# A change to a kernel

A Trainium2 kernel in raw Bass. Each change is traced through the code before it is run; then its result is given, and at the end why.

## The inputs

From the reference program:

~~~python
D_MODEL = 1024
BATCH = 1
SEQ = 512
DEPTH = 1
F32 = jnp.float32
EPS = 1e-6
MEM_LEN = 256
GRID_W = 64
CONV_W = 3
ML_HEADS = 4
ML_HEAD_DIM = 128
ML_WIDTH = ML_HEADS * ML_HEAD_DIM
ML_CHUNK = 64
NA_HEADS = 8
NA_HEAD_DIM = 64
NA_WIDTH = NA_HEADS * NA_HEAD_DIM
NA_WIN_ROWS_MAX = 8
NA_WIN_COLS = 16
XA_HEADS = 4
XA_HEAD_DIM = 128
XA_WIDTH = XA_HEADS * XA_HEAD_DIM
N_BRANCHES = 3
D_FF = 2816
IN_SPLITS = (ML_WIDTH, ML_WIDTH, ML_WIDTH, ML_WIDTH, 4 * ML_HEADS, 3 * NA_WIDTH, XA_WIDTH, N_BRANCHES * D_MODEL)
IN_WIDTH = sum(IN_SPLITS)
NEG_INIT = -1e30
DEPTH_2 = 2
N_A = DEPTH_2 // 2
N_B = DEPTH_2 - N_A
N_HEADS = 16
HEAD_DIM = D_MODEL // N_HEADS
Q_BLOCK = 128
_drawn_inputs = setup_inputs
def setup_inputs(seed=0):
    out = dict(first_inputs(seed))
    for name, value in second_inputs(seed + 1).items():
        if name != "x":
            out[name + "_2"] = value
    return out
def setup_inputs(seed=0):
    import zlib
    import numpy as np
    out = dict(_drawn_inputs(seed))
    spreads = {}
    factors = {'b_ml_igate': 8.0,
     'b_ml_conv': 7.156,
     'ml_norm_g': 2.826,
     'na_rpb': 5.397,
     'mem_norm_g': 8.0,
     'b_merge_gate': 8.0,
     'b_ffn_conv': 4.186,
     'attn_norm_2': 3.394,
     'ffn_norm_2': 5.395,
     'kv_norm_2': 28.728,
     'k_norm_2': 32.707,
     'q_norm_2': 27.253}
    for name, (base, spread) in spreads.items():
        noise = np.random.default_rng([zlib.crc32(name.encode()), seed]).standard_normal(out[name].shape)
        drawn = base * np.exp(spread * noise) if base else spread * noise
        out[name] = __import__('jax').numpy.asarray(drawn.astype(out[name].dtype))
    for name, factor in factors.items():
        out[name] = (out[name] * factor).astype(out[name].dtype)
    return out
~~~

## The kernel

This version passes the check below. Parts that the changes do not touch are left out, as marked.

~~~python
import numpy as np
import concourse.bass as bass
from concourse import mybir
F32 = mybir.dt.float32
F32R = mybir.dt.float32r
ALU = mybir.AluOpType
ACT = mybir.ActivationFunctionType
AX = mybir.AxisListType
P = 128
D = 1024
KB = D // P
S = 512
TB = S // P
M = 256
MB = M // P
F = 2816
FB = F // P
NSLOT = 4
UW = KB * P
EPS = 1e-6
NEG = -1e30
ML_H, XA_H, FA_PAIRS, NA_PAIRS = 4, 4, 8, 4
ROWS, GRID = 8, 64
QC, KC = P // ROWS, M // ROWS
KEY0 = (0, 64, 192, 256)
VAR = (0, 1, 1, 2)
VCH = 7
DOWN_KC = (8, 7, 7)
_COLS = [("mix_g", KB), ("mem_g", KB), ("mlc0", 8), ("mlc1", 8), ("mlc2", 8), ("mlb", 8), ("mlg", 4),
# ... lines 30 to 33 left out
COL, NCOL = {}, 0
# ... lines 35 to 37 left out
SLOTS = []
# ... lines 39 to 56 left out
def finishing(st):
    if not st or st[0] not in ("ml", "end") or st[1] == 0:
        return ()
    return (st[2],) if st[0] == "ml" else ((0, 1), (2,), (), (3,))[st[2]]
UNITS = [u for u, _ in SLOTS if u is not None]
UIDX = {u: n for n, u in enumerate(UNITS)}
NATT = len(UNITS)
BIAS_AFTER = {("naq", 0): 0, ("naq", 1): 1, ("naq", 3): 2, ("mlq", 0): 3}
STEPS = [s for _, s in SLOTS if s is not None and s[0] in ("xa", "na")]
SIDX = {s: n for n, s in enumerate(STEPS)}
LEV = {}
VEV = {}
VSRC = {}
EXTRA = []
GATE_T = [_un for _un, _ in SLOTS].index(("gate", 0))
# ... lines 72 to 74 left out
    if _prev is not None and _prev[0] in ("memv", "nav", "mlv"):
# ... lines 76 to 89 left out
U, O = {}, {}
# ... lines 91 to 93 left out
    U[_n], O[_n] = _u, _o
    _u, _o = _u + _nu, _o + _no
UM, OM = U["merge"] - 8, O["merge"] - 8
FA_L = 7
_o = O["fa"] + FA_L * FA_PAIRS
for _n, _nu, _no in (("bout", 8, 8), ("up2", 44, 44), ("down2", 24, 8)):
    U[_n], O[_n] = _u, _o
    _u, _o = _u + _nu, _o + _no
NUNITS = _u
HALF = ("mlq", "mlk", "mlo", "mg")
SPL = {"mem": 0, "x": 8, "out": 16, "down0": 24, "aout": 32, "down1": 40, "bout": 48}
NORM = {"mem": 0, "x": 1, "out": 2, "down0": 3, "aout": 4, "down1": 5, "bout": 6}
def two_blocks(nc, A, out):
    base = (nc.sbuf_base + 63) // 64 * 64
    top = [base]
    def fixed(name, shape, dt=F32):
        t = nc.alloc_sbuf_tensor_at(name, shape, dt, offset=top[0])
        n = 4
        for d in shape[1:]:
            n *= d
        top[0] += (n + 31) // 32 * 32
        return t
    X = fixed("X", [P, KB, S])
    XH = fixed("XH", [P, KB, S], F32R)
    XL = fixed("XL", [P, KB, S], F32R)
    RAW = fixed("RAW", [P, NSLOT, UW])
    WH = fixed("WH", [P, NSLOT, UW], F32R)
    WL = fixed("WL", [P, NSLOT, UW], F32R)
    R = fixed("R", [P, S])
    RM = fixed("RM", [P, M])
    SS = fixed("SS", [P, S])
    SQ = fixed("SQ", [P, S])
    TA = fixed("TA", [P, S])
    TC = fixed("TC", [P, S])
    TD = fixed("TD", [P, S])
    TE = fixed("TE", [P, S])
    ONES = fixed("ONES", [P, P])
    BLK = fixed("BLK", [P, P])
    IDN = fixed("IDN", [P, P])
    LO = fixed("LO", [P, P])
    UP = fixed("UP", [P, P])
    PAR = fixed("PAR", [P, NCOL])
    HB = fixed("HB", [P, 24])
    UT = fixed("UT", [P, TB, 64])
    EPSC = fixed("EPSC", [P, 2])
    GE = fixed("GE", [P, KB])
    MX = fixed("MX", [P, 2])
    NX = fixed("NX", [P, 2])
    RS = fixed("RS", [P, 2])
    RI = fixed("RI", [P, 2])
    zone = top[0]
    assert zone + 91 * 1024 <= nc.sbuf_usable_end, (zone, nc.sbuf_usable_end)
    def at(name, kib, shape, dt=F32):
        n = 4
        for d in shape[1:]:
            n *= d
        assert kib * 1024 + n <= 91 * 1024
        return nc.alloc_sbuf_tensor_at(name, shape, dt, offset=zone + int(kib * 1024))
    NM = at("NM", 90, [P, 2, P])
    Y = at("Y", 0, [P, 12, S])
    MEMT = at("MEMT", 0, [P, KB, M])
    SX = at("SX", 24, [P, 2, S])
    PT = at("PT", 28, [P, 2, S])
    PB = at("PB", 32, [P, 3, S])
    ZERO = at("ZERO", 32, [P, M])
    GU = at("GU", 34, [64, 2, S])
    Q = at("Q", 38, [P, 2, S])
    SO = at("SO", 42, [P, 2, S])
    V = at("V", 46, [P, 2, TB, P])
    K = at("K", 50, [P, 2, S])
    XQ = at("XQ", 38, [P, 4, S])
    MK = at("MK", 46, [P, 4, M])
    MV = at("MV", 50, [P, MB, 4 * P])
    GT = at("GT", 54, [64, 4, S])
    UE = at("UE", 54, [P, ML_H, 4, S])
    MH = at("MH", 62, [P, KB, M], F32R)
    ML = at("ML", 70, [P, KB, M], F32R)
    QN = at("QN", 62, [P, 2, S])
    KN = at("KN", 66, [P, 2, S])
    VN = at("VN", 70, [P, 2, VCH, P])
    BN = at("BN", 77, [P, 2, 2, 3, M])
    FI = at("FI", 86, [P, 2, S])
    EG = at("EG", 74, [P, 6, S])
    YH = at("YH", 24, [P, 12, S], F32R)
    YL = at("YL", 48, [P, 12, S], F32R)
    GH = at("GH", 0, [P, KB, S], F32R)
    GL = at("GL", 72, [P, KB, S], F32R)
    FH = at("FH", 0, [P, FB, S], F32R)
    FL = at("FL", 44, [P, FB, S], F32R)
    AH = at("AH", 0, [P, KB, S], F32R)
    AL = at("AL", 16, [P, KB, S], F32R)
    FQ = at("FQ", 32, [P, 2, S])
    FK = at("FK", 36, [P, 2, S])
    FV = at("FV", 40, [P, 2, TB, P])
    FG = at("FG", 44, [P, 2, S])
    FX = at("FX", 48, [P, 2, S])
    FP = at("FP", 52, [P, 2, S])
    CB = at("CB", 56, [P, 2, 2, S])
    FY = at("FY", 64, [P, KB, S])
    FC = at("FC", 80, [16, 3, S])
    NMR = at("NMR", 86, [P, 2, P], F32R)
    IDR = at("IDR", 87, [P, P], F32R)
    UE_AT = (0, 3, 2, 1)
    bank = [nc.alloc_psum_tensor(f"bank{b}", [P, S], F32) for b in range(8)]
    LB = bank[0:2]
    SB = bank[2:4]
    TRB = bank[4:6]
    OB = bank[6:8]
    NB = bank[7]
    gates_d = nc.dram_tensor("gates_scratch", [2, 64, S], F32, kind="Internal").ap()
    fc_d = nc.dram_tensor("forget_scratch", [16, S], F32, kind="Internal").ap()
    sem = nc.alloc_semaphore
    raw_full = [sem(f"raw_full{s}") for s in range(NSLOT)]
    hi_ready, lo_ready, unit_done = sem("hi_ready"), sem("lo_ready"), sem("unit_done")
    lin_free = sem("lin_free")
# ... lines 209 to 229 left out
    cb_in = [sem("cb_in0"), sem("cb_in1")]
    q_raw, q_sq, q_sum, q_ms, q_rs, fg_ready = (
        sem(n) for n in ("q_raw", "q_sq", "q_sum", "q_ms", "q_rs", "fg_ready"))
    f_src, f_trs, f_v, f_g, f_th, f_epi = (sem(n) for n in ("f_src", "f_trs", "f_v", "f_g", "f_th", "f_epi"))
    fs_full, fs_read, fmx, fp_exp, fp_ready, ft_full, ft_out, fpv, fo_free, fy = (
        sem(n) for n in ("fs_full", "fs_read", "fmx", "fp_exp", "fp_ready", "ft_full", "ft_out", "fpv", "fo_free",
                         "fy"))
# ... lines 237 to 239 left out
    def col(name, n=0, rows=slice(0, P)):
        return PAR[rows, bass.ds(COL[name] + n, 1)]
    def blk(t, n):
        return t[:, bass.ds(n, 1), :].rearrange("p o s -> p (o s)")
    block = nc.Block()
    block.__enter__()
    @block.sync
    def _(sp):
        def load(u0, j, i, per, src, width):
            s = (u0 + j) % NSLOT
            if u0 + j >= NSLOT:
                sp.wait_ge(lo_ready, i * per + (u0 + j - NSLOT + 1))
            sp.dma_start(RAW[:, s, 0:width], src).then_inc(raw_full[s], 16)
        def stream(name, w, iters, per):
            with sp.Fori(0, iters) as i:
                for j in range(per):
                    load(U[name], j, i, per, w[bass.ds(i * per + j, 1), :, :].rearrange("o p n -> p (o n)"), UW)
        def stream_down(name, w):
            with sp.Fori(0, 2) as i:
                for j in range(12):
                    k0 = sum(DOWN_KC[:j % 3]) * P
                    kw = DOWN_KC[j % 3] * P
                    load(U[name], j, i, 12,
                         w[bass.ds(i * 4 + j // 3, 1), :, k0:k0 + kw].rearrange("o p n -> p (o n)"), kw)
        sp.dma_start(PAR[:], A["par"]).then_inc(par_in, 16)
        sp.dma_start(MEMT[:, 0:KB // 2, :], A["mem"][:, 0:KB // 2, :]).then_inc(mem_in[0], 16)
        for u in range(NATT):
            wd = UW // 2 if UNITS[u][0] == "br" else UW
            load(0, u, 0, 0, A["w_att"][u, :, 0:wd], wd)
            if u == 0:
                sp.dma_start(MEMT[:, KB // 2:KB, :], A["mem"][:, KB // 2:KB, :]).then_inc(mem_in[1], 16)
            if u < 4:
                sp.dma_start(X[:, 2 * u:2 * u + 2, :], A["x"][:, 2 * u:2 * u + 2, :]).then_inc(x_in[u], 16)
# ... lines 273 to 280 left out
            if heads:
# ... lines 282 to 284 left out
                else:
                    sp.wait_ge(o_free, 2 + 4)
                for h in heads:
                    for g in range(2):
                        for d in range(2):
                            row = gates_d[g, 32 * d + h, :]
                            sp.dma_start(UE[:, UE_AT[h], 2 * g + d, :], row.partition_broadcast(P)).then_inc(ue_in, 16)
        for j in range(4):
            n, b = (j + 2) // 3, (j + 2) % 3
# ... lines 294 to 307 left out
        stream("up1", A["w_up1"], 11, 4)
        stream_down("down1", A["w_down1"])
        load(U["f"], 0, 0, 0, A["w_f"], UW)
        for p in range(FA_PAIRS + 1):
            for j in range(4):
                if p < FA_PAIRS:
                    load(U["fa"], 4 * p + j, 0, 0, A["w_fa"][4 * p + j, :, :], UW)
                if p >= 1 and j == 2:
                    pp = p - 1
                    if pp == 0:
                        sp.wait_ge(fc_out, 16)
                    if pp >= 2:
                        sp.wait_ge(fs_read, 8 * (pp - 1))
                    for h in range(2):
                        sp.dma_start(CB[:, pp % 2, h, :], fc_d[2 * pp + h, :].partition_broadcast(P))\
                            .then_inc(cb_in[pp % 2], 16)
        stream("bout", A["w_bout"], 2, 4)
        stream("up2", A["w_up2"], 11, 4)
        stream_down("down2", A["w_down2"])
        for n in range(KB):
            sp.wait_ge(lin_free, O["down2"] + n + 3)
            sp.dma_start(out[n, :, :], X[:, n, :]).then_inc(out_done, 16)
        sp.wait_ge(out_done, 16 * KB)
    @block.gpsimd
    def _(pool):
        def lo(u0, j, i, per):
            s = (u0 + j) % NSLOT
            pool.wait_ge(hi_ready, i * per + (u0 + j + 1))
            nc.gpsimd.tensor_tensor(WL[:, s, :], RAW[:, s, :], WH[:, s, :].bitcast(F32), ALU.subtract)\
                .then_inc(lo_ready, 1)
        def los(name, iters, per):
            with pool.Fori(0, iters) as i:
                for j in range(per):
                    lo(U[name], j, i, per)
# ... lines 342 to 366 left out
                def select(first, count, base, step):
                    for j in range(2):
                        r = BN[:, p % 2, j, v, ROWS * first:ROWS * (first + count)].rearrange(
                            "p (c r) -> p c r", r=ROWS)
                        last = nc.gpsimd.affine_select(
                            out=r, in_=r, compare_op=ALU.is_ge, fill=NEG, base=base + step * ROWS * first,
                            pattern=[[step * ROWS, count], [0, ROWS]], channel_multiplier=-step)
                    return last
# ... lines 375 to 405 left out
    def _(act):
        A_ = nc.scalar.activation
        def hi(u0, j, i, per):
            if not isinstance(i, int) or u0 + j + i * per < NUNITS:
                s = (u0 + j) % NSLOT
                act.wait_ge(raw_full[s], i * (16 * per // NSLOT) + 16 * ((u0 + j) // NSLOT + 1))
                if u0 + j >= NSLOT:
                    act.wait_ge(unit_done, i * per + (u0 + j - NSLOT + 1))
                A_(WH[:, s, :], RAW[:, s, :], ACT.Copy).then_inc(hi_ready, 1)
        AHEAD = 3
        LN_EXP = "natural_log_exp_and_others"
        def split(src, n, name, g, dst, width=S):
            c = SPL[name] + n
            if c >= 2:
                act.wait_ge(split_ready, c - 1)
            A_((SQ, TE)[c % 2][:, 0:width], src, ACT.Square)
            A_(dst, src, ACT.Identity, scale=g).then_inc(sq_ready, 1)
        def rstd(name, dst, width, inv):
            if name != "down0":
                act.preload_act_table_set(LN_EXP)
            act.wait_ge(norm_sum, NORM[name] + 1)
            A_(TE[:, 0:width], NB[:, 0:width], ACT.Ln, scale=inv, bias=EPSC[:, 0:1])
            act.drain()
            A_(dst, TE[:, 0:width], ACT.Exp, scale=-0.5).then_inc(r_ready, 1)
# ... lines 430 to 437 left out
        def x_split(n):
            if n % 2 == 0:
                act.wait_ge(x_in[n // 2], 16)
            split(X[:, n, :], n, "x", col("mix_g", n), XH[:, n, :])
# ... lines 442 to 524 left out
        def merged_hi(i, n):
            act.wait_ge(mrg, i * 2 + (n + 1))
            A_(blk(GH, i * 2 + n), TA[:], ACT.Copy).then_inc(mrg_hi, 1)
# ... lines 528 to 541 left out
        def residual(name, iters, per, outs, gain, last=False):
            def body(i, at_end):
                for j in range(per):
                    if not (at_end and j + AHEAD >= per):
                        hi(U[name], j + AHEAD, i, per)
                    if (j + 1) % (per // outs) == 0:
                        n = j // (per // outs)
                        nn = i * outs + n
                        if not last:
                            act.wait_ge(lin_free, i * outs + (O[name] + n + 3))
                            act.wait_ge(split_ready, i * outs + (SPL[name] + n))
                            A_(blk(XH, nn), blk(X, nn), ACT.Identity, scale=col(gain, nn))
                            if name == "down0":
                                A_(TE[:], blk(X, nn), ACT.Square, scale=GE[:, bass.ds(nn, 1)])
                            A_(SQ[:], blk(X, nn), ACT.Square).then_inc(sq_ready, 1)
            if last:
                body(0, False)
                body(1, True)
            else:
                with act.Fori(0, iters) as i:
                    body(i, False)
                act.wait_ge(split_ready, SPL[name] + KB)
                if name == "down0":
                    act.preload_act_table_set(LN_EXP)
                    act.wait_ge(fin_sum, 1)
                    A_(TD[:], bank[6][:], ACT.Ln, scale=1.0 / D, bias=EPSC[:, 1:2])
                    act.wait_ge(norm_sum, NORM[name] + 1)
                    act.drain()
                    A_(SS[:], TD[:], ACT.Exp, scale=-0.5)
                rstd(name, R[:], S, 1.0 / D)
        def up(name, l, iters, fn):
            with act.Fori(0, iters) as i:
                for n in range(2):
                    hi(U[name], 2 * n + AHEAD, i, 4)
                    act.wait_ge(conv_ready, i * 2 + (FB * l + n + 1))
                    A_(TD[:], TC[:], fn).then_inc(glu_ready, 1)
                    hi(U[name], 2 * n + 1 + AHEAD, i, 4)
                    act.wait_ge(ff_ready, i * 2 + (FB * l + n + 1))
                    A_(blk(FH, i * 2 + n), TA[:], ACT.Copy).then_inc(ffh_ready, 1)
        residual("out", 2, 4, 4, "fg0")
        up("up0", 0, 11, ACT.Gelu_apprx_tanh)
        residual("down0", 2, 12, 4, "ag0")
        with act.Fori(0, 2) as i:
            for n in range(4):
                for r in range(3):
                    hi(U["ain"], 3 * n + r + AHEAD, i, 12)
                act.wait_ge(a_ready, i * 4 + (n + 1))
                A_(blk(AH, i * 4 + n), TA[:], ACT.Copy).then_inc(ah_ready, 1)
        residual("aout", 2, 4, 4, "fg1")
        up("up1", 1, 11, ACT.Silu)
        residual("down1", 2, 12, 4, "kvg")
        def other_split(half):
            with act.Fori(4 * half, 4 * half + 4) as i:
                A_(blk(AH, i), blk(X, i), ACT.Identity, scale=col("ag1", i)).then_inc(ah_ready, 1)
        hi(U["f"], AHEAD, 0, 0)
        other_split(0)
        def o_split(n):
            act.wait_ge(fy, n + 1)
            if n == 0:
                act.wait_ge(unit_done, U["bout"])
            A_(AH[:, n, :], FY[:, n, :], ACT.Copy).then_inc(oh_ready, 1)
        for p in range(FA_PAIRS + 1):
            for s in range(4):
                if p < FA_PAIRS:
                    hi(U["fa"], 4 * p + s + AHEAD, 0, 0)
                if p >= 1:
                    g = 4 * (p - 1) + s
                    nk = P * (s + 1)
                    for j in range(2):
                        act.wait_ge(fmx, 2 * g + j + 1)
                        A_(FX[:, j, 0:nk], FX[:, j, 0:nk], ACT.Exp, bias=NX[:, j:j + 1],
                           accum_out=RS[:, j:j + 1]).then_inc(fp_exp, 1)
                if p < FA_PAIRS and s in (1, 2):
                    act.wait_ge(q_ms, 2 * p + s)
                    A_(TD[:], SS[:], ACT.Ln)
                    act.drain()
                    A_(TD[:], TD[:], ACT.Exp, scale=-0.5).then_inc(q_rs, 1)
                if p < FA_PAIRS and s < 2:
                    act.wait_ge(q_raw, 2 * p + s + 1)
                    A_(SQ[:], TA[:], ACT.Square).then_inc(q_sq, 1)
                if p == 0 and s == 0:
                    other_split(1)
# ... lines 624 to 633 left out
                if p == 0 and s == 3:
                    act.wait_ge(fgate_dve, 2)
                    act.dma_start(fc_d[:, :], FC[:, 1, :]).then_inc(fc_out, 16)
                if p < FA_PAIRS and s == 3:
                    act.wait_ge(f_g, p + 1)
                    A_(TE[:], TC[:], ACT.Exp, scale=-1.0).then_inc(f_th, 1)
                    act.drain()
                    A_(TE[:], TE[:], ACT.Ln, bias=ONES[:, 0:1])
                    act.drain()
                    A_(FG[:, p % 2, :], TE[:], ACT.Exp, scale=-1.0).then_inc(fg_ready, 1)
                if p >= 1:
                    for j in range(2):
                        act.wait_ge(ft_full, 2 * g + j + 1)
                        if g >= 1:
                            act.wait_ge(fpv, 2 * g + j - 1)
                        A_(FP[:, j, 0:nk], TRB[j][:, 0:nk], ACT.Copy).then_inc(ft_out, 1)
                if p == FA_PAIRS and s >= 1:
                    o_split(2 * s - 2)
                    o_split(2 * s - 1)
        for n in (6, 7):
            o_split(n)
        residual("bout", 2, 4, 4, "fg2")
        up("up2", 2, 11, ACT.Silu)
        residual("down2", 2, 12, 4, None, last=True)
    @block.vector
    def _(dve):
        v = nc.vector
        def split(src, n, name, g, h, l, width=S, acc=SS):
            c = SPL[name] + n
            dve.wait_ge(sq_ready, c + 1)
            v.tensor_tensor(acc[:, 0:width], acc[:, 0:width], (SQ, TE)[c % 2][:, 0:width], ALU.add)
            v.scalar_tensor_tensor(out=l, in0=src, scalar=g, in1=h.bitcast(F32), op0=ALU.mult,
                                   op1=ALU.subtract).then_inc(split_ready, 1)
# ... lines 667 to 682 left out
        def x_split(n):
            split(X[:, n, :], n, "x", col("mix_g", n), XH[:, n, :], XL[:, n, :])
            dve.drain()
        def by_rows(t, columns):
            return t.rearrange("p (c r) -> p r c" if columns else "p (r c) -> p r c", c=GRID)
        def read_lin(ev, out_, in1, scalar=None):
            b = LB[LEV[ev] % 2]
            in0 = b[:, 0:in1.shape[1]]
            if ev[0] in ("naq", "nak", "nav"):
                in0, in1, out_ = by_rows(in0, False), by_rows(in1, False), by_rows(out_, True)
            if scalar is None:
                v.tensor_tensor(out_, in0, in1, ALU.mult).then_inc(lin_free, 1)
            else:
                v.scalar_tensor_tensor(out=out_, in0=in0, scalar=scalar, in1=in1, op0=ALU.mult,
                                       op1=ALU.mult).then_inc(lin_free, 1)
# ... lines 698 to 717 left out
        def finish_head(h):
            dve.wait_ge(h_rs, h + 1)
            v.scalar_tensor_tensor(out=Y[:, 8 + h, :], in0=FI[:, 0, :], scalar=col("mlg", h), in1=TD[:],
                                   op0=ALU.mult, op1=ALU.mult).then_inc(y_done, 1)
            dve.drain()
        def branch(gates, b, bank_):
            v.scalar_tensor_tensor(out=gates[b], in0=gates[b], scalar=1.0, in1=bank_[:], op0=ALU.add, op1=ALU.mult)\
                .then_inc(lin_free, 1)
            dve.drain()
            if b == 1:
                v.tensor_tensor(gates[0], gates[0], gates[1], ALU.add)
                dve.drain()
        halfs = 0
        extras = 0
        MC = 0.25 * 128 ** -0.5
# ... lines 733 to 917 left out
        def merged(i, n, gates):
            v.tensor_tensor(gates[0], gates[0], gates[2], ALU.add)
            dve.drain()
            v.tensor_scalar(TA[:], gates[0], 0.5, None, ALU.mult).then_inc(mrg, 1)
            dve.wait_ge(mrg_hi, i * 2 + (n + 1))
            v.tensor_tensor(blk(GL, i * 2 + n), TA[:], blk(GH, i * 2 + n).bitcast(F32), ALU.subtract)\
                .then_inc(mrg_lo, 1)
            dve.drain()
# ... lines 926 to 945 left out
        def residual(name, iters, per, outs, gain, last=False):
            v.memset(SS[:], 0.0)
            if name == "down0":
                v.memset(TC[:], 0.0)
            dve.drain()
            with dve.Fori(0, iters) as i:
                for n in range(outs):
                    nn = i * outs + n
                    dve.wait_ge(unit_done, i * per + (U[name] + (n + 1) * per // outs))
                    v.tensor_tensor(blk(X, nn), blk(X, nn), LB[(O[name] + n) % 2][:], ALU.add).then_inc(lin_free, 1)
                    if not last:
                        dve.drain()
                        dve.wait_ge(sq_ready, i * outs + (SPL[name] + n + 1))
                        v.tensor_tensor(SS[:], SS[:], SQ[:], ALU.add)
                        if name == "down0":
                            v.tensor_tensor(TC[:], TC[:], TE[:], ALU.add)
                        v.scalar_tensor_tensor(out=blk(XL, nn), in0=blk(X, nn), scalar=col(gain, nn),
                                               in1=blk(XH, nn).bitcast(F32), op0=ALU.mult, op1=ALU.subtract)\
                            .then_inc(split_ready, 1)
            if not last:
                dve.wait_ge(r_ready, NORM[name] + 1)
# ... lines 967 to 1008 left out
        v.memset(TE[0:16, :], 1.0)
        dve.wait_ge(unit_done, U["f"] + 1)
        v.tensor_tensor(FC[:, 1, :], LB[O["f"] % 2][0:16, :], R[0:16, :], ALU.mult).then_inc(lin_free, 1)
        def other_split(half):
            with dve.Fori(4 * half, 4 * half + 4) as i:
                dve.wait_ge(ah_ready, i + (KB + 1))
                v.scalar_tensor_tensor(out=blk(AL, i), in0=blk(X, i), scalar=col("ag1", i),
                                       in1=blk(AH, i).bitcast(F32), op0=ALU.mult, op1=ALU.subtract)\
                    .then_inc(al_ready, 1)
        other_split(0)
        def o_split(n):
            dve.wait_ge(oh_ready, n + 1)
            v.tensor_tensor(AL[:, n, :], FY[:, n, :], AH[:, n, :].bitcast(F32), ALU.subtract).then_inc(ol_ready, 1)
        def o_gate(pp):
            dve.wait_ge(fpv, 8 * (pp + 1))
            dve.wait_ge(fg_ready, pp + 1)
            v.tensor_tensor(FY[:, pp, :], OB[0][:], FG[:, pp % 2, :], ALU.mult).then_inc(fo_free, 1)
            dve.drain().then_inc(fy, 1)
        for p in range(FA_PAIRS + 1):
            o0 = O["fa"] + FA_L * p
            for s in range(4):
                if p >= 1:
                    pp = p - 1
                    g = 4 * pp + s
                    nk = P * (s + 1)
                    if s == 0:
                        dve.wait_ge(cb_in[pp % 2], 32 * (pp // 2 + 1))
                    for j in range(2):
                        dve.wait_ge(fs_full, 2 * g + j + 1)
                        if g >= 1:
                            dve.wait_ge(ft_full, 2 * g + j - 1)
                        v.tensor_tensor_reduce(out=FX[:, j, 0:nk], in0=SB[j][:, 0:nk], in1=CB[:, pp % 2, j, 0:nk],
                                               scale=1.0, scalar=NEG, op0=ALU.add, op1=ALU.max,
                                               accum_out=MX[:, j:j + 1]).then_inc(fs_read, 1)
                        dve.drain()
                        v.tensor_scalar(NX[:, j:j + 1], MX[:, j:j + 1], -1.0, None, ALU.mult).then_inc(fmx, 1)
                    for j in range(2):
                        dve.wait_ge(fp_exp, 2 * g + j + 1)
                        v.reciprocal(RI[:, j:j + 1], RS[:, j:j + 1])
                        dve.drain()
                        v.tensor_scalar(FX[:, j, 0:nk], FX[:, j, 0:nk], RI[:, j:j + 1], None, ALU.mult)\
                            .then_inc(fp_ready, 1)
                if p < FA_PAIRS:
                    if s in (1, 2):
                        dve.wait_ge(q_sum, 2 * p + s)
                        v.tensor_scalar(SS[:], LB[(o0 + (1, 3)[s - 1]) % 2][:], 1.0 / 64, EPSC[:, 0:1], ALU.mult,
                                        ALU.add).then_inc(lin_free, 1)
                        dve.drain().then_inc(q_ms, 1)
                        dve.wait_ge(q_rs, 2 * p + s)
                        v.tensor_tensor(SS[:], SS[:], TD[:], ALU.mult)
                        v.scalar_tensor_tensor(out=TA[:], in0=TA[:], scalar=col("kn" if s == 1 else "qn"),
                                               in1=TD[:], op0=ALU.mult, op1=ALU.mult)
# ... lines 1061 to 1065 left out
                        v.tensor_tensor((FK if s == 1 else FQ)[:, p % 2, :], TA[:], SS[:], ALU.mult)\
                            .then_inc(f_epi, 1)
                        dve.drain()
                    if s == 3:
                        dve.wait_ge(f_trs, p + 1)
                        v.tensor_copy(FV[:, p % 2, :, :], LB[(o0 + 5) % 2][:].rearrange("p (t c) -> p t c", c=P))\
                            .then_inc(lin_free, 1)
                        dve.drain().then_inc(f_v, 1)
                    dve.wait_ge(unit_done, U["fa"] + 4 * p + s + 1)
                    b = LB[(o0 + (0, 2, 4, 6)[s]) % 2]
                    if s < 2:
                        v.tensor_tensor(TA[:], b[:], R[:], ALU.mult).then_inc(lin_free, 1)
                        dve.drain().then_inc(q_raw, 1)
                        if p == 0 and s == 0:
                            other_split(1)
# ... lines 1081 to 1084 left out
                            v.tensor_copy(FC[:, 2, :], FC[:, 1, :]).then_inc(fgate_dve, 1)
                    elif s == 2:
                        if p:
                            dve.wait_ge(f_th, p)
                        v.tensor_tensor(TC[:], b[:], R[:], ALU.mult).then_inc(lin_free, 1)
                        dve.drain().then_inc(f_src, 1)
                        if p == 0:
                            dve.wait_ge(fgate_act, 1)
# ... lines 1093 to 1096 left out
                    else:
                        v.tensor_tensor(TC[:], b[:], R[:], ALU.mult).then_inc(lin_free, 1)
                        dve.drain()
                        v.tensor_scalar(TC[:], TC[:], -87.0, None, ALU.max)
                        dve.drain().then_inc(f_g, 1)
                if p >= 2 and s == 0:
                    o_gate(p - 2)
                if p == FA_PAIRS and s >= 1:
                    o_split(2 * s - 2)
                    o_split(2 * s - 1)
        o_split(6)
        o_gate(7)
        o_split(7)
        residual("bout", 2, 4, 4, "fg2")
# ... lines 1111 to 1113 left out
    def _(pe):
        mm = nc.tensor.matmul
        def unit(u0, j, i, per, kc, xh, xl, k0, dst, start=True, stop=True, width=S, ready=None, before_last=None):
            s = (u0 + j) % NSLOT
            pe.wait_ge(lo_ready, i * per + (u0 + j + 1))
            for k in range(kc):
                if before_last and k == kc - 1:
                    before_last()
                if ready:
                    pe.wait_ge(ready[0], ready[1] + k + 1)
                w = slice(k * P, (k + 1) * P)
                a, b = xh[:, k0 + k, 0:width], xl[:, k0 + k, 0:width]
                mm(dst[:, 0:width], WH[:, s, w], a, start=start and k == 0, stop=False)
                mm(dst[:, 0:width], WH[:, s, w], b, start=False, stop=False)
                last = mm(dst[:, 0:width], WL[:, s, w], a, start=False, stop=stop and k == kc - 1)
            last.then_inc(unit_done, 1)
        def norm(name, src, width, total):
            pe.wait_ge(split_ready, total)
            if NORM[name]:
                pe.wait_ge(r_ready, NORM[name])
            if name == "down0":
                mm(bank[6][:], ONES[:], TC[:], start=True, stop=True).then_inc(fin_sum, 1)
            mm(NB[:, 0:width], ONES[:], src, start=True, stop=True).then_inc(norm_sum, 1)
        pe.wait_ge(consts, 8)
        pe.wait_ge(masks, 1)
        def need(un):
            pe.wait_ge(epi_done, UIDX[un] + 1)
# ... lines 1141 to 1253 left out
        def branch(u0, o0, j, i, b):
            pe.wait_ge(lin_free, i * 12 + (o0 + j + 1))
            unit(u0, j, i, 12, 4, YH, YL, 4 * b, LB[(o0 + j) % 2],
                 ready=(mrg_lo, 0) if isinstance(i, int) and j == 0 else None)
# ... lines 1258 to 1266 left out
        def linear(name, iters, per, xh, xl, ready, norm_of=None, before_last=None):
            def body(i, first):
                for j in range(per):
                    pe.wait_ge(lin_free, i * per + (O[name] + j + 1))
                    if first and j == 0:
                        unit(U[name], j, i, per, KB, xh, xl, 0, LB[O[name] % 2], ready=ready,
                             before_last=before_last)
                        if norm_of:
                            norm(norm_of, SS[:], S, SPL[norm_of] + KB)
                    else:
                        unit(U[name], j, i, per, KB, xh, xl, 0, LB[(O[name] + j) % 2])
            body(0, True)
            with pe.Fori(1, iters) as i:
                body(i, False)
        def down(name, l):
            with pe.Fori(0, 2) as i:
                for j in range(12):
                    if j % 3 == 0:
                        pe.wait_ge(lin_free, i * 4 + (O[name] + j // 3 + 1))
                    k0 = sum(DOWN_KC[:j % 3])
                    unit(U[name], j, i, 12, DOWN_KC[j % 3], FH, FL, k0, LB[(O[name] + j // 3) % 2],
                         start=j % 3 == 0, stop=j % 3 == 2, ready=(ffl_ready, FB * l + k0) if j < 3 else None)
        def after(name):
            return (split_ready, SPL[name])
# ... lines 1291 to 1296 left out
        down("down1", 1)
        pe.wait_ge(lin_free, O["f"] + 1)
        unit(U["f"], 0, 0, 0, KB, XH, XL, 0, LB[O["f"] % 2], ready=after("down1"))
        norm("down1", SS[:], S, SPL["down1"] + KB)
        def f_products(pp, s):
            g = 4 * pp + s
            for j in range(2):
                pe.wait_ge(ft_out, 2 * g + j + 1)
                if s == 0 and j == 0:
                    pe.wait_ge(f_v, pp + 1)
                    if pp:
                        pe.wait_ge(fo_free, pp)
                for k in range(s + 1):
                    last = mm(OB[0][64 * j:64 * j + 64, P * s:P * (s + 1)], FV[:, pp % 2, k, 64 * j:64 * j + 64],
                              FP[:, j, k * P:(k + 1) * P], start=k == 0, stop=k == s)
                last.then_inc(fpv, 1)
        for p in range(FA_PAIRS + 1):
            o0 = O["fa"] + FA_L * p
            for s in range(4):
                if p >= 1:
# ... lines 1317 to 1319 left out
                    if g == 0:
                        pe.wait_ge(mask_ready, 1)
                    if s == 0:
                        pe.wait_ge(f_epi, 2 * p)
                    for j in range(2):
                        if g >= 1:
                            pe.wait_ge(fs_read, 2 * g + j - 1)
                        r = slice(64 * j, 64 * j + 64)
                        mm(SB[j][:, 0:nk], FQ[r, pp % 2, P * s:P * (s + 1)], FK[r, pp % 2, 0:nk], start=True,
                           stop=False)
                        for h in range(2):
                            last = mm(SB[j][:, P * s + 64 * h:P * s + 64 * h + 64], NMR[r, h, :], IDR[r, r],
                                      start=False, stop=h == 1)
                        last.then_inc(fs_full, 1)
                if p < FA_PAIRS:
                    o = o0 + (0, 1, 3, 5)[s]
                    pe.wait_ge(lin_free, o + 1)
                    if s in (1, 2):
                        pe.wait_ge(q_sq, 2 * p + s)
                        mm(LB[o % 2][:], BLK[:], SQ[:], start=True, stop=True).then_inc(q_sum, 1)
                    if s == 3:
                        pe.wait_ge(f_src, p + 1)
                        for k in range(TB):
                            last = nc.tensor.transpose(LB[o % 2][:, P * k:P * (k + 1)], TC[:, P * k:P * (k + 1)],
                                                       IDN[:])
                        last.then_inc(f_trs, 1)
                    if s >= 1:
                        o += 1
                        pe.wait_ge(lin_free, o + 1)
                    xh, xl = ((XH, XL), (AH, AL), (XH, XL), (AH, AL))[s]
                    unit(U["fa"], 4 * p + s, 0, 0, KB, xh, xl, 0, LB[o % 2],
                         ready=(al_ready, KB) if p == 0 and s == 1 else None)
                if p >= 1:
                    if s >= 1:
                        f_products(pp, s - 1)
                    elif p >= 2:
                        f_products(pp - 1, 3)
                    for j in range(2):
                        pe.wait_ge(fp_ready, 2 * g + j + 1)
                        if g >= 1:
                            pe.wait_ge(ft_out, 2 * g + j - 1)
                        for k in range(s + 1):
                            last = nc.tensor.transpose(TRB[j][:, P * k:P * (k + 1)], FX[:, j, P * k:P * (k + 1)],
                                                       IDN[:])
                        last.then_inc(ft_full, 1)
        linear("bout", 2, 4, AH, AL, (ol_ready, 0), before_last=lambda: f_products(FA_PAIRS - 1, 3))
        linear("up2", 11, 4, XH, XL, after("bout"), "bout")
        down("down2", 2)
    block.__exit__(None, None, None)
def _units(w):
    k, n = w.shape
    return np.ascontiguousarray(w.reshape(k // P, P, n // P, P).transpose(2, 1, 0, 3).reshape(n // P, P, k))
def _cols(v):
    return np.asarray(v).reshape(-1, P).T
def kernel(**inp):
# ... lines 1375 to 1389 left out
    of = {"memk": kv[0:4], "memv": kv[4:8], "xq": xq, "naq": na[0], "nak": na[1], "nav": na[2],
          "gate": _units(wg), "mlq": ml[0], "mlk": ml[1], "mlv": ml[2], "mlo": ml[3]}
# ... lines 1392 to 1398 left out
    def pairs(w, parts):
        u = _units(w)
        n = len(u) // parts
        return np.ascontiguousarray(u.reshape(parts, n, P, -1).transpose(1, 0, 2, 3).reshape(parts * n, P, -1))
# ... lines 1403 to 1405 left out
    w_fa = np.stack([x[p] for p in range(FA_PAIRS) for x in (uk, uq, uv, ug)])
# ... lines 1407 to 1419 left out
    par = {"mix_g": g["mix_norm_g"][0], "mem_g": g["mem_norm_g"][0], "mlb": g["b_ml_conv"][0],
# ... lines 1421 to 1423 left out
           "kn": np.tile(g["k_norm_2"], 2), "qn": np.tile(g["q_norm_2"][0], 2)}
# ... lines 1425 to 1443 left out
    aps = {k: nc.dram_tensor("in_" + k, a.shape, F32, kind="ExternalInput").ap() for k, a in arrays.items()}
    out = nc.dram_tensor("out_x", (KB, P, S), F32, kind="ExternalOutput").ap()
# ... lines 1446 to 1449 left out
~~~

## The check

Each version is built for the chip and then run in the instruction-level simulator with its race detector on. The run must end, and the outputs must be finite and agree with the reference within bounds. A version can fail by a data race, a semaphore race, a deadlock, NaN or inf, wrong values, a read of memory that it has not written, or a refusal by the build. The simulator fills memory that was never written with NaN and refuses most reads of bytes that still belong to an earlier tile.

## Change 1, to the kernel above

~~~diff
--- before.py
+++ after.py
@@ -241,6 +241,13 @@
         return PAR[rows, bass.ds(COL[name] + n, 1)]
     def blk(t, n):
         return t[:, bass.ds(n, 1), :].rearrange("p o s -> p (o s)")
+    def fa_rounds(engine, round_):
+        round_(0)
+        round_(1)
+        with engine.Fori(0, (FA_PAIRS - 2) // 2) as i:
+            round_(2, i)
+            round_(3, i)
+        round_(FA_PAIRS)
     block = nc.Block()
     block.__enter__()
     @block.sync
@@ -308,19 +315,22 @@
         stream("up1", A["w_up1"], 11, 4)
         stream_down("down1", A["w_down1"])
         load(U["f"], 0, 0, 0, A["w_f"], UW)
-        for p in range(FA_PAIRS + 1):
+        def round_(p, i=0):
             for j in range(4):
                 if p < FA_PAIRS:
-                    load(U["fa"], 4 * p + j, 0, 0, A["w_fa"][4 * p + j, :, :], UW)
+                    load(U["fa"], 4 * p + j, i, 8,
+                         A["w_fa"][bass.ds(i * 8 + (4 * p + j), 1), :, :].rearrange("o p n -> p (o n)"), UW)
                 if p >= 1 and j == 2:
                     pp = p - 1
                     if pp == 0:
                         sp.wait_ge(fc_out, 16)
-                    if pp >= 2:
-                        sp.wait_ge(fs_read, 8 * (pp - 1))
+                    if pp >= 1:
+                        sp.wait_ge(fs_read, i * 16 + max(8 * (pp - 1), 1))
                     for h in range(2):
-                        sp.dma_start(CB[:, pp % 2, h, :], fc_d[2 * pp + h, :].partition_broadcast(P))\
+                        row = fc_d[bass.ds(i * 4 + (2 * pp + h), 1), :].rearrange("o s -> (o s)")
+                        sp.dma_start(CB[:, pp % 2, h, :], row.partition_broadcast(P))\
                             .then_inc(cb_in[pp % 2], 16)
+        fa_rounds(sp, round_)
         stream("bout", A["w_bout"], 2, 4)
         stream("up2", A["w_up2"], 11, 4)
         stream_down("down2", A["w_down2"])
@@ -600,24 +610,24 @@
             if n == 0:
                 act.wait_ge(unit_done, U["bout"])
             A_(AH[:, n, :], FY[:, n, :], ACT.Copy).then_inc(oh_ready, 1)
-        for p in range(FA_PAIRS + 1):
+        def round_(p, i=0):
             for s in range(4):
                 if p < FA_PAIRS:
-                    hi(U["fa"], 4 * p + s + AHEAD, 0, 0)
+                    hi(U["fa"], 4 * p + s + AHEAD, i, 8)
                 if p >= 1:
                     g = 4 * (p - 1) + s
                     nk = P * (s + 1)
                     for j in range(2):
-                        act.wait_ge(fmx, 2 * g + j + 1)
+                        act.wait_ge(fmx, i * 16 + (2 * g + j + 1))
                         A_(FX[:, j, 0:nk], FX[:, j, 0:nk], ACT.Exp, bias=NX[:, j:j + 1],
                            accum_out=RS[:, j:j + 1]).then_inc(fp_exp, 1)
                 if p < FA_PAIRS and s in (1, 2):
-                    act.wait_ge(q_ms, 2 * p + s)
+                    act.wait_ge(q_ms, i * 4 + (2 * p + s))
                     A_(TD[:], SS[:], ACT.Ln)
                     act.drain()
                     A_(TD[:], TD[:], ACT.Exp, scale=-0.5).then_inc(q_rs, 1)
                 if p < FA_PAIRS and s < 2:
-                    act.wait_ge(q_raw, 2 * p + s + 1)
+                    act.wait_ge(q_raw, i * 4 + (2 * p + s + 1))
                     A_(SQ[:], TA[:], ACT.Square).then_inc(q_sq, 1)
                 if p == 0 and s == 0:
                     other_split(1)
@@ -635,7 +645,7 @@
                     act.wait_ge(fgate_dve, 2)
                     act.dma_start(fc_d[:, :], FC[:, 1, :]).then_inc(fc_out, 16)
                 if p < FA_PAIRS and s == 3:
-                    act.wait_ge(f_g, p + 1)
+                    act.wait_ge(f_g, i * 2 + (p + 1))
                     A_(TE[:], TC[:], ACT.Exp, scale=-1.0).then_inc(f_th, 1)
                     act.drain()
                     A_(TE[:], TE[:], ACT.Ln, bias=ONES[:, 0:1])
@@ -643,13 +653,14 @@
                     A_(FG[:, p % 2, :], TE[:], ACT.Exp, scale=-1.0).then_inc(fg_ready, 1)
                 if p >= 1:
                     for j in range(2):
-                        act.wait_ge(ft_full, 2 * g + j + 1)
+                        act.wait_ge(ft_full, i * 16 + (2 * g + j + 1))
                         if g >= 1:
-                            act.wait_ge(fpv, 2 * g + j - 1)
+                            act.wait_ge(fpv, i * 16 + (2 * g + j - 1))
                         A_(FP[:, j, 0:nk], TRB[j][:, 0:nk], ACT.Copy).then_inc(ft_out, 1)
                 if p == FA_PAIRS and s >= 1:
                     o_split(2 * s - 2)
                     o_split(2 * s - 1)
+        fa_rounds(act, round_)
         for n in (6, 7):
             o_split(n)
         residual("bout", 2, 4, 4, "fg2")
@@ -1019,12 +1030,12 @@
         def o_split(n):
             dve.wait_ge(oh_ready, n + 1)
             v.tensor_tensor(AL[:, n, :], FY[:, n, :], AH[:, n, :].bitcast(F32), ALU.subtract).then_inc(ol_ready, 1)
-        def o_gate(pp):
-            dve.wait_ge(fpv, 8 * (pp + 1))
-            dve.wait_ge(fg_ready, pp + 1)
-            v.tensor_tensor(FY[:, pp, :], OB[0][:], FG[:, pp % 2, :], ALU.mult).then_inc(fo_free, 1)
+        def o_gate(pp, i=0):
+            dve.wait_ge(fpv, i * 16 + 8 * (pp + 1))
+            dve.wait_ge(fg_ready, i * 2 + (pp + 1))
+            v.tensor_tensor(blk(FY, i * 2 + pp), OB[0][:], FG[:, pp % 2, :], ALU.mult).then_inc(fo_free, 1)
             dve.drain().then_inc(fy, 1)
-        for p in range(FA_PAIRS + 1):
+        def round_(p, i=0):
             o0 = O["fa"] + FA_L * p
             for s in range(4):
                 if p >= 1:
@@ -1032,29 +1043,29 @@
                     g = 4 * pp + s
                     nk = P * (s + 1)
                     if s == 0:
-                        dve.wait_ge(cb_in[pp % 2], 32 * (pp // 2 + 1))
+                        dve.wait_ge(cb_in[pp % 2], i * 32 + 32 * (pp // 2 + 1))
                     for j in range(2):
-                        dve.wait_ge(fs_full, 2 * g + j + 1)
+                        dve.wait_ge(fs_full, i * 16 + (2 * g + j + 1))
                         if g >= 1:
-                            dve.wait_ge(ft_full, 2 * g + j - 1)
+                            dve.wait_ge(ft_full, i * 16 + (2 * g + j - 1))
                         v.tensor_tensor_reduce(out=FX[:, j, 0:nk], in0=SB[j][:, 0:nk], in1=CB[:, pp % 2, j, 0:nk],
                                                scale=1.0, scalar=NEG, op0=ALU.add, op1=ALU.max,
                                                accum_out=MX[:, j:j + 1]).then_inc(fs_read, 1)
                         dve.drain()
                         v.tensor_scalar(NX[:, j:j + 1], MX[:, j:j + 1], -1.0, None, ALU.mult).then_inc(fmx, 1)
                     for j in range(2):
-                        dve.wait_ge(fp_exp, 2 * g + j + 1)
+                        dve.wait_ge(fp_exp, i * 16 + (2 * g + j + 1))
                         v.reciprocal(RI[:, j:j + 1], RS[:, j:j + 1])
                         dve.drain()
                         v.tensor_scalar(FX[:, j, 0:nk], FX[:, j, 0:nk], RI[:, j:j + 1], None, ALU.mult)\
                             .then_inc(fp_ready, 1)
                 if p < FA_PAIRS:
                     if s in (1, 2):
-                        dve.wait_ge(q_sum, 2 * p + s)
+                        dve.wait_ge(q_sum, i * 4 + (2 * p + s))
                         v.tensor_scalar(SS[:], LB[(o0 + (1, 3)[s - 1]) % 2][:], 1.0 / 64, EPSC[:, 0:1], ALU.mult,
                                         ALU.add).then_inc(lin_free, 1)
                         dve.drain().then_inc(q_ms, 1)
-                        dve.wait_ge(q_rs, 2 * p + s)
+                        dve.wait_ge(q_rs, i * 4 + (2 * p + s))
                         v.tensor_tensor(SS[:], SS[:], TD[:], ALU.mult)
                         v.scalar_tensor_tensor(out=TA[:], in0=TA[:], scalar=col("kn" if s == 1 else "qn"),
                                                in1=TD[:], op0=ALU.mult, op1=ALU.mult)
@@ -1067,11 +1078,11 @@
                             .then_inc(f_epi, 1)
                         dve.drain()
                     if s == 3:
-                        dve.wait_ge(f_trs, p + 1)
+                        dve.wait_ge(f_trs, i * 2 + (p + 1))
                         v.tensor_copy(FV[:, p % 2, :, :], LB[(o0 + 5) % 2][:].rearrange("p (t c) -> p t c", c=P))\
                             .then_inc(lin_free, 1)
                         dve.drain().then_inc(f_v, 1)
-                    dve.wait_ge(unit_done, U["fa"] + 4 * p + s + 1)
+                    dve.wait_ge(unit_done, i * 8 + (U["fa"] + 4 * p + s + 1))
                     b = LB[(o0 + (0, 2, 4, 6)[s]) % 2]
                     if s < 2:
                         v.tensor_tensor(TA[:], b[:], R[:], ALU.mult).then_inc(lin_free, 1)
@@ -1085,7 +1096,7 @@
                             v.tensor_copy(FC[:, 2, :], FC[:, 1, :]).then_inc(fgate_dve, 1)
                     elif s == 2:
                         if p:
-                            dve.wait_ge(f_th, p)
+                            dve.wait_ge(f_th, i * 2 + p)
                         v.tensor_tensor(TC[:], b[:], R[:], ALU.mult).then_inc(lin_free, 1)
                         dve.drain().then_inc(f_src, 1)
                         if p == 0:
@@ -1100,10 +1111,11 @@
                         v.tensor_scalar(TC[:], TC[:], -87.0, None, ALU.max)
                         dve.drain().then_inc(f_g, 1)
                 if p >= 2 and s == 0:
-                    o_gate(p - 2)
+                    o_gate(p - 2, i)
                 if p == FA_PAIRS and s >= 1:
                     o_split(2 * s - 2)
                     o_split(2 * s - 1)
+        fa_rounds(dve, round_)
         o_split(6)
         o_gate(7)
         o_split(7)
@@ -1298,19 +1310,19 @@
         pe.wait_ge(lin_free, O["f"] + 1)
         unit(U["f"], 0, 0, 0, KB, XH, XL, 0, LB[O["f"] % 2], ready=after("down1"))
         norm("down1", SS[:], S, SPL["down1"] + KB)
-        def f_products(pp, s):
+        def f_products(pp, s, i=0):
             g = 4 * pp + s
             for j in range(2):
-                pe.wait_ge(ft_out, 2 * g + j + 1)
+                pe.wait_ge(ft_out, i * 16 + (2 * g + j + 1))
                 if s == 0 and j == 0:
-                    pe.wait_ge(f_v, pp + 1)
+                    pe.wait_ge(f_v, i * 2 + (pp + 1))
                     if pp:
-                        pe.wait_ge(fo_free, pp)
+                        pe.wait_ge(fo_free, i * 2 + pp)
                 for k in range(s + 1):
                     last = mm(OB[0][64 * j:64 * j + 64, P * s:P * (s + 1)], FV[:, pp % 2, k, 64 * j:64 * j + 64],
                               FP[:, j, k * P:(k + 1) * P], start=k == 0, stop=k == s)
                 last.then_inc(fpv, 1)
-        for p in range(FA_PAIRS + 1):
+        def round_(p, i=0):
             o0 = O["fa"] + FA_L * p
             for s in range(4):
                 if p >= 1:
@@ -1320,10 +1332,10 @@
                     if g == 0:
                         pe.wait_ge(mask_ready, 1)
                     if s == 0:
-                        pe.wait_ge(f_epi, 2 * p)
+                        pe.wait_ge(f_epi, i * 4 + 2 * p)
                     for j in range(2):
                         if g >= 1:
-                            pe.wait_ge(fs_read, 2 * g + j - 1)
+                            pe.wait_ge(fs_read, i * 16 + (2 * g + j - 1))
                         r = slice(64 * j, 64 * j + 64)
                         mm(SB[j][:, 0:nk], FQ[r, pp % 2, P * s:P * (s + 1)], FK[r, pp % 2, 0:nk], start=True,
                            stop=False)
@@ -1333,35 +1345,36 @@
                         last.then_inc(fs_full, 1)
                 if p < FA_PAIRS:
                     o = o0 + (0, 1, 3, 5)[s]
-                    pe.wait_ge(lin_free, o + 1)
+                    pe.wait_ge(lin_free, i * 14 + (o + 1))
                     if s in (1, 2):
-                        pe.wait_ge(q_sq, 2 * p + s)
+                        pe.wait_ge(q_sq, i * 4 + (2 * p + s))
                         mm(LB[o % 2][:], BLK[:], SQ[:], start=True, stop=True).then_inc(q_sum, 1)
                     if s == 3:
-                        pe.wait_ge(f_src, p + 1)
+                        pe.wait_ge(f_src, i * 2 + (p + 1))
                         for k in range(TB):
                             last = nc.tensor.transpose(LB[o % 2][:, P * k:P * (k + 1)], TC[:, P * k:P * (k + 1)],
                                                        IDN[:])
                         last.then_inc(f_trs, 1)
                     if s >= 1:
                         o += 1
-                        pe.wait_ge(lin_free, o + 1)
+                        pe.wait_ge(lin_free, i * 14 + (o + 1))
                     xh, xl = ((XH, XL), (AH, AL), (XH, XL), (AH, AL))[s]
-                    unit(U["fa"], 4 * p + s, 0, 0, KB, xh, xl, 0, LB[o % 2],
+                    unit(U["fa"], 4 * p + s, i, 8, KB, xh, xl, 0, LB[o % 2],
                          ready=(al_ready, KB) if p == 0 and s == 1 else None)
                 if p >= 1:
                     if s >= 1:
-                        f_products(pp, s - 1)
+                        f_products(pp, s - 1, i)
                     elif p >= 2:
-                        f_products(pp - 1, 3)
+                        f_products(pp - 1, 3, i)
                     for j in range(2):
-                        pe.wait_ge(fp_ready, 2 * g + j + 1)
+                        pe.wait_ge(fp_ready, i * 16 + (2 * g + j + 1))
                         if g >= 1:
-                            pe.wait_ge(ft_out, 2 * g + j - 1)
+                            pe.wait_ge(ft_out, i * 16 + (2 * g + j - 1))
                         for k in range(s + 1):
                             last = nc.tensor.transpose(TRB[j][:, P * k:P * (k + 1)], FX[:, j, P * k:P * (k + 1)],
                                                        IDN[:])
                         last.then_inc(ft_full, 1)
+        fa_rounds(pe, round_)
         linear("bout", 2, 4, AH, AL, (ol_ready, 0), before_last=lambda: f_products(FA_PAIRS - 1, 3))
         linear("up2", 11, 4, XH, XL, after("bout"), "bout")
         down("down2", 2)
~~~

### Trace

1. The diff, hunk by hunk.
 - New helper `fa_rounds(engine, round_)`: rounds 0 and 1 in Python, `Fori(0, 3)` over `round_(2, i)` and `round_(3, i)`, then `round_(8)`.
 - sync: unit loads from `w_fa`, CB loads from `fc_d`, the `fs_read` wait; RAW, CB, `raw_full`, `cb_in`.
 - scalar: `hi` with period 8; waits on `fmx`, `q_ms`, `q_raw`, `f_g`, `ft_full`, `fpv`.
 - vector: `o_gate` with dynamic FY block; waits on `cb_in`, `fs_full`, `ft_full`, `fp_exp`, `q_sum`, `q_rs`, `f_trs`, `unit_done`, `f_th`, `fpv`, `fg_ready`.
 - tensor: `f_products` and the round; waits on `ft_out`, `f_v`, `fo_free`, `f_epi`, `fs_read`, `lin_free`, `q_sq`, `f_src`, `fp_ready`; units with period 8.

2. Which rounds run? The real round is p + 2i. Trip 0 gives 2, 3; trip 1 gives 4, 5; trip 2 gives 6, 7. With 0, 1 and 8 outside, all nine occur once and in order, on all four engines.

3. Do the Python conditions still decide correctly inside the loop? `p == 0`, `p == FA_PAIRS`, `if g >= 1`, `if pp:`, `p >= 2` and `if p:` have the same truth for real rounds 2 to 7 as for p = 2 and 3. The smallest g there is 4. The buffer choices `p % 2` and `pp % 2` are unaffected by adding 2i.

4. PSUM bank choice: a round advances `o0` by FA_L = 7, so a trip advances it by 14, which is even. `LB[(o0 + ...) % 2]` from p = 2 or 3 is therefore the right bank on every trip. DVE increments `lin_free` in a round at: the four projection reads, two statistics reads, one FV copy, in total 7. The PE wait `i * 14 + (o + 1)` for trip 1, p = 2, s = 0 is 14 + O+14+1 = O+29; the old value at p = 4 was O+28+1. Equal.

5. Weight slots. Eight units a trip make two per slot, so `(u0 + j) % NSLOT` repeats. `hi` waits `raw_full[s]` at i * (16*8//4) = 32i plus `16 * ((u0 + j) // NSLOT + 1)`, which is two loads of 16. `lo_ready` and `unit_done` take 8i. The last `hi` of trip 2, p = 3, s = 3 has j = 12+3+3 = 18, real unit 16+18 = 34, as before for 4*7+3+3. The guard on NUNITS is skipped only when i is a loop value; 34 lies in the bout units, so the load exists. The sync stream's `w_fa` index ends at 16+15 = 31, the last of 32 rows. The GpSimd subtract code is untouched by the diff and its count sequence is in any case unchanged.

6. The new `fs_read` wait deserves real values. DVE makes 8 reads per pair.
 - Real pair 1 (i = 0, pp = 1): max(0, 1) = 1; formerly no wait.
 - Pair 2 (pp = 2): 8; its CB half was last read by pair 0, reads 1 to 8. Sufficient.
 - Pair 3 (i = 1, pp = 1): 17; pair 1 ends at 16, so one more than necessary.
 - Pair 4: 24, pair 5: 33, pair 6: 40, pair 7 (p = 8, i = 0): 48. Needed: 24, 32, 40, 48. All sufficient.

7. Can the extra one deadlock? Take pair 1: SP stands in round 2 after issuing unit 10. Read 1 happens in DVE round 1, s = 0. It needs `fs_full` 1, hence `f_epi` 2 from round 0, and `cb_in[0]` at 32, issued in SP round 1. Everything before uses units 0 to 3 for matmul and ACT's `hi` through unit 7, all already issued. It can be met. Pair 3: SP stands in round 4 after unit 18. Read 17 is pair 2's first, DVE round 3, s = 0, needing CB of pair 2 (issued in SP round 3) and projections of round 2, units 8 to 11; ACT's `hi` at round 3, s = 0 is unit 15. No dependence on a later SP instruction. Pair 5 is the same pattern shifted: read 33 in round 5, with unit 26 issued.

8. `cb_in`. DVE waits `i * 32 + 32 * (pp // 2 + 1)`. Pair 1: 32; pair 2: 64 on `cb_in[0]`; pair 3: 32+32 = 64 on `cb_in[1]`; pair 6: 64+64 = 128; pair 7: 32*4 = 128. Each pair gives two DMAs of 16. The Trainium skill's DMA page warns that increments of a later DMA may fill an earlier count when both are in flight on one semaphore. Does that happen? The later pair on the same semaphore is issued only after `fs_read` shows a read of the earlier pair, which itself followed the full `cb_in` count. The two DMAs of one pair are waited on together at the full 32. Closed.

9. `fc_d` rows: `i * 4 + (2 * pp + h)`. Trip 2, p = 3, h = 1: 8+5 = 13, pair 6's second row. Round 8 gives 14 and 15. The size-one leading dimension folds away, leaving one contiguous row of 512 for `partition_broadcast`, the same shape as before, now with a register-held offset. A repeated DMA source is allowed. Its first read follows `fc_out` in round 1, program order on SP before the loop.

10. Attention counters, period 16 for two pairs of 8: `fmx`, `fp_exp`, `fp_ready`, `ft_full`, `ft_out`, `fs_full`, `fpv`. Trip 2, p = 3, s = 3, j = 1: g = 11, wait 32+24 = 56 = 2*27+2 for real g = 27. Correct. The backward waits `2 * g + j - 1` get the same 16i. `fpv` gets two per step, so `o_gate` at trip 1, p = 2 waits 16+8 = 24, the end of real pair 2.

11. Counters of two per round use 4i: `q_ms`, `q_raw`, `q_sum`, `q_rs`, `q_sq`, `f_epi`. Those of one per round use 2i: `f_g`, `f_th`, `f_trs`, `f_src`, `f_v`, `fo_free`, `fg_ready`. `f_epi` at trip 2, p = 3: 8+6 = 14 = 2*7. In `f_products`, s = 0, trip 1, p = 2: `f_v` 2+2 = 4 and `fo_free` 2+1 = 3, real pair 3. `f_products(pp - 1, 3, i)` at p = 2 has g = 3, waits 16i+7 and 16i+8; right for real pair 2i.

12. FY. `blk(FY, i * 2 + pp)` writes blocks 0 to 5 in the loop, 6 in round 8 and 7 after it. A dynamic block write on VectorE already has the form `blk(X, nn)`. The ACT reads follow `fy` n+1, incremented on a drain. All dynamic writes precede round 8 on DVE.

13. The tail: `f_products(FA_PAIRS - 1, 3)` and `o_gate(7)` take i = 0 with the true pair number, so `ft_out` 63 and 64, `fpv` 64. Right.

14. Unseen lines inside the vector round (between the normalisation product and the FK/FQ write, and three other groups) and in the tensor and scalar rounds are unchanged; nothing printed shows a stale count in them, and no verdict rests on them.

15. ACT uses Ln, Exp, Copy, Square and Identity around the loop. The Trainium skill's ScalarE page says cheap functions appear in every set and one set has both exp and ln, while a missing function gives garbage; a back-end pass places loads before activations that need them, so a loop body does not alter the function computed.

16. Weighing: no printed count, slot, bank parity or address departs from the unrolled one except the stronger `fs_read` waits, which can be met. The riskiest new access is the dynamic `fc_d` row broadcast into CB, protected by `sp.wait_ge(fs_read, i * 16 + max(8 * (pp - 1), 1))`. What remains is the builder's handling of that register-offset broadcast or of the many loop expressions. The forecast is a pass.

Verdict before the run: it passes the check (chance of passing: 85 in 100).

### Result

The version passed the check.

## Why change 1 passed

A near version failed with a data race:

~~~text
RaceCondition: Single-core race (core 0)
WRITE(CB_116) without proper synchronization with prior op READ(CB_116) which is DVE instruction #1261, but this WRITE is only synchronized with DVE instructions through #1254. The current op is SDMA packets on HWDGE queue of SP (qSPDynamicHW) engines 0,1,2,3,4,5,6,7,8,9,10,11,12,13,14,15 (#318 on engine 0).
[cut]
~~~

From that version to this one:

~~~diff
--- before.py
+++ after.py
@@ -325,8 +325,9 @@
                     if pp == 0:
                         sp.wait_ge(fc_out, 16)
-                    if pp >= 2:
-                        sp.wait_ge(fs_read, i * 16 + 8 * (pp - 1))
+                    if pp >= 1:
+                        sp.wait_ge(fs_read, i * 16 + max(8 * (pp - 1), 1))
                     for h in range(2):
-                        sp.dma_start(CB[:, pp % 2, h, :], fc_d[bass.ds(i * 4 + (2 * pp + h), 1), :].rearrange("o s -> (o s)").partition_broadcast(P))\
+                        row = fc_d[bass.ds(i * 4 + (2 * pp + h), 1), :].rearrange("o s -> (o s)")
+                        sp.dma_start(CB[:, pp % 2, h, :], row.partition_broadcast(P))\
                             .then_inc(cb_in[pp % 2], 16)
         fa_rounds(sp, round_)
~~~

The helper compiles real rounds 2 to 7 as `round_(2, i)` and `round_(3, i)`, so on SP `pp` is only 1 or 2 there. Real pairs 3 and 5 are therefore traced with pp = 1. The unrolled kernel protected them with `if pp >= 2` on the real number: pair 3 waited for `fs_read` 16. The near version kept that test on the template number, so pairs 3 and 5 were loaded with no `fs_read` wait.

Before pair 3's load, SP's last such wait was 8, for pair 2. The weight chain orders a little more. Unit 18 waits for unit 14's low part, whose `hi` ACT issues in round 2, s = 3, after `fmx` 14. Reads 15 and 16 of pair 1, which use `CB[:, 1, ...]`, stay unordered with the write. That fits the message: a write on SP's queue, a DVE read #1261, synchronization only through #1254. The pair is likely, since the message does not name the round.

The passing version has `if pp >= 1` with `i * 16 + max(8 * (pp - 1), 1)`. It gives 17 and 33 for pairs 3 and 5, where 16 and 32 are needed. Reads 17 and 33 occur in rounds 3 and 5, before SP's rounds 4 and 6, so they can be met. The rule, that reads of a buffer must be ordered before its overwrite, comes from the message; the counts come from the code.

The trace in hindsight. The forecast was right. Step 6 decided it by recounting `fs_read` per real pair; step 7 showed that the extra one, 17 or 33, cannot block SP. Step 3's list leaves out SP's old test `pp >= 2`, the one condition whose truth changes under the loop, though step 6 covers its replacement. Step 14 says "three other groups" are left out inside the vector round; the round has two besides the one it names. Steps 14 and 15 rest on left-out lines and on table loads placed by the back end. The pass settles, for the simulator, the doubt in step 16 about the register-offset broadcast; a chip was not run.

To carry over. When unrolled rounds become a loop over a two-round template, re-evaluate each Python condition that guards a wait, using the real round number. A guard that skips the first rounds may also skip the same template round on later trips, leaving a double-buffered DMA destination unprotected.
